# A change to a kernel

A Trainium2 kernel in Tile. Each change is traced through the code before it is run; then its result is given, and at the end why.

## The inputs

From the reference program:

~~~python
D_MODEL = 1024
BATCH = 1
SEQ = 256
DEPTH = 2
GRID_W = 64
CTX_LEN = 256
N_MIXERS = 2
N_MOD = 6
NORM_EPS = 1e-6
POS_BASE = 10000.0
RNN_WIDTH = 1280
RNN_HEADS = 5
RNN_BLOCK = RNN_WIDTH // RNN_HEADS
CONV_WIDTH = 4
CONV_PAD_LEFT = 2
CONV_PAD_RIGHT = CONV_WIDTH - 1 - CONV_PAD_LEFT
LRU_C = 8.0
LAMBDA_MIN = 0.9
LAMBDA_MAX = 0.999
SGU_WIDTH = 2048
SGU_HEADS = 8
SGU_GROUP = SGU_WIDTH // SGU_HEADS
CHUNK = 128
N_EXPERTS = 64
TOP_K = 8
N_GROUPS = 8
TOPK_GROUPS = 4
EXPERTS_PER_GROUP = N_EXPERTS // N_GROUPS
EXPERT_FF = 256
SHARED_FF = 256
ROUTED_SCALE = 2.5
MOE_BLOCK = 128
kernel_name = 'hybrid_rglru_sgu_moe_dit'
_first_inputs = setup_inputs
_narrow_inputs = setup_inputs
~~~

The reference program's inputs, by name, type and shape:

~~~text
x: float32 [1, 256, 1024]
c: float32 [1, 1024]
ctx: float32 [1, 256, 1024]
c_ctx: float32 [1024]
ada_w: float32 [2, 1024, 6144]
ada_b: float32 [2, 6144]
mix_norm_g: float32 [2, 1024]
ffn_norm_g: float32 [2, 1024]
a_w_in: float32 [1, 1024, 2560]
a_conv_w: float32 [1, 4, 1280]
a_conv_b: float32 [1, 1280]
a_gate_r_w: float32 [1, 2, 5, 256, 256]
a_gate_r_b: float32 [1, 2, 1280]
a_gate_i_w: float32 [1, 2, 5, 256, 256]
a_gate_i_b: float32 [1, 2, 1280]
a_lambda: float32 [1, 2, 1280]
a_w_out: float32 [1, 1280, 1024]
b_w_in: float32 [1, 1024, 4096]
b_ln_g: float32 [1, 2048]
b_ln_b: float32 [1, 2048]
b_w_s: float32 [1, 8, 128, 128]
b_b_s: float32 [1, 8, 128]
b_w_out: float32 [1, 2048, 1024]
router_w: float32 [2, 1024, 64]
router_b: float32 [2, 64]
moe_w_gu: float32 [2, 64, 1024, 512]
moe_w_down: float32 [2, 64, 256, 1024]
shared_w_gu: float32 [2, 1024, 512]
shared_w_down: float32 [2, 256, 1024]
final_norm_g: float32 [1024]
~~~

## The kernel

This version passes the check below. Parts that the changes do not touch are left out, as marked.

~~~python
from collections import deque
from contextlib import ExitStack
import numpy as np
import concourse.bass as bass
import concourse.tile as tile
from concourse import mybir
from concourse.bass import ds
F32 = mybir.dt.float32
F32R = mybir.dt.float32r
BF = mybir.dt.bfloat16
I32 = mybir.dt.int32
AF = mybir.ActivationFunctionType
OP = mybir.AluOpType
AX = mybir.AxisListType
P = 128
D = 1024
KD = 8
T = 256
E = 64
NL = 2
# ... lines 21 to 59 stand in the diff
    out = []
    i = 0
    while i < 4:
        n = 1
        while i + n < 4 and units[i + n] == (units[i][0], units[i][1] + 32 * n):
            n += 1
        w = 4 if (n == 4 and i == 0) else 2 if (n >= 2 and i % 2 == 0) else 1
        out.append((units[i][0], units[i][1], 32 * i, 32 * w))
        i += w
    return out
RK, GROUPS = make_plan()
NG = len(GROUPS)
def batch_tiles():
    seen, out = set(), []
    for b in range(NG // 2):
        new = []
        for g in GROUPS[2 * b:2 * b + 2]:
            n = []
            for q, _ in g:
                if q not in seen:
                    seen.add(q)
                    n.append(q)
            new.append(n)
        out.append([(p, q) for n in new for p in range(2) for q in n] + [(2, q) for n in new for q in n])
    return out
BATCH_TILES = batch_tiles()
COLS = {}
def make_consts():
    parts = []
    def put(name, a):
        o = sum(p.shape[1] for p in parts)
        COLS[name] = (o, a.shape[1])
        parts.append(np.ascontiguousarray(a, dtype=np.float32))
    i = np.arange(P)
    put("ident", np.eye(P))
    put("ltri", (i[:, None] < i[None, :]).astype(np.float32))
# ... lines 96 to 105 stand in the diff
    for g, us in enumerate(GROUPS):
        for n, (q, j) in enumerate(us):
            jc[32 * n:32 * n + 32, g] = j + 1 + np.arange(32)
    put("jcol", jc)
    return np.ascontiguousarray(np.concatenate(parts, axis=1))
CONSTS = make_consts()
def make_pe():
    quarter = D // 4
    omega = 1.0 / (np.float32(10000.0) ** (np.arange(quarter, dtype=np.float32) / np.float32(quarter)))
    omega = omega.astype(np.float32)
    def emb(n):
        p = np.arange(n, dtype=np.float32)[:, None] * omega[None, :]
        return np.concatenate([np.sin(p), np.cos(p)], axis=-1)
# ... lines 119 to 121 left out
    return np.ascontiguousarray(np.concatenate(both, axis=1).astype(np.float32))
def prep(i):
    g = {k: np.asarray(v) for k, v in i.items()}
    def col(a):
# ... lines 126 to 129 left out
    o["c"] = col(g["c"])
    o["cc"] = col(g["c_ctx"])
# ... lines 132 to 135 left out
    o["fin_g"] = col(g["final_norm_g"])
    o["a_in"] = g["a_w_in"].reshape(8, P, 10, 2, P).transpose(2, 1, 3, 0, 4).reshape(10, P, 2048)
    o["a_cw"] = g["a_conv_w"].reshape(4, 10, P).transpose(2, 0, 1)
    o["a_cb"] = col(g["a_conv_b"])
# ... lines 140 to 157 left out
    o["m_gu"] = g["moe_w_gu"].reshape(128, 2, 4, P, 512).transpose(0, 1, 3, 2, 4).reshape(128, 2, P, 2048)
    o["m_dn"] = g["moe_w_down"].reshape(128, 2, P, D).transpose(0, 2, 1, 3).reshape(128, P, 2048)
    o["s_gu"] = g["shared_w_gu"].reshape(2, 8, P, 2, 2, P).transpose(0, 3, 2, 4, 1, 5).reshape(2, 2, P, 2048)
    o["s_dn"] = g["shared_w_down"].reshape(2, 2, P, D).transpose(0, 2, 1, 3).reshape(2, P, 2048)
    o = {k: np.ascontiguousarray(v) for k, v in o.items()}
# ... lines 163 to 165 left out
class Stream:
    def __init__(self, nc):
        self.nc = nc
        self.loads, self.tiles, self.where = [], [], []
        self.slots = deque()
        self.freed, self.base, self.taken = set(), 0, 0
        self.ready = {None}
    def grow(self, pool, name, n):
        self.slots.extend([(pool, name)] * n)
        self.pump()
    def shrink(self, pool):
        assert all(w[0] is not pool for w in self.where[self.base:])
        self.slots = deque(x for x in self.slots if x[0] is not pool)
    def add(self, name, fn, need=None):
        self.loads.append((name, fn, need))
    def pump(self):
        while len(self.tiles) < len(self.loads) and self.slots:
            name, fn, need = self.loads[len(self.tiles)]
            if need not in self.ready:
                break
            w = self.slots.popleft()
            t = w[0].tile([P, 2048], F32, name=w[1])
            self.where.append(w)
            self.tiles.append(t)
            fn(t)
    def take(self, name):
        self.pump()
        n = self.reserve(name)
        return n, self.tile(n)
    def reserve(self, name):
        n = self.taken
        self.taken += 1
        assert self.loads[n][0] == name, (self.loads[n][0], name)
        return n
    def tile(self, n):
        self.pump()
        assert n < len(self.tiles), (n, self.loads[n][0])
        return self.tiles[n]
    def free(self, n):
        self.freed.add(n)
        while self.base in self.freed:
            self.slots.append(self.where[self.base])
            self.base += 1
        self.pump()
def build(nc, tc, a, dbg=None):
    es = ExitStack()
    with es:
        pp = es.enter_context(tc.tile_pool(name="pp", bufs=1))
# ... lines 214 to 219 left out
def _body(nc, tc, a, pp, rp, ps, ps1, dr, dbg):
    V, S, G, PE = nc.vector, nc.scalar, nc.gpsimd, nc.tensor
    st = Stream(nc)
    def mm(out, lhsT, rhs, start, stop):
        PE.matmul(out, lhsT, rhs, start=start, stop=stop, skip_group_check=True)
    def mm3(out, wh, wl, xh, xl, start, stop):
        mm(out, wh, xh, start, False)
        mm(out, wh, xl, False, False)
        mm(out, wl, xh, False, stop)
    def bank(shape=(P, 512)):
        return ps.tile(list(shape), F32, name="b")
    def bcast_row(src, n, off=0):
        return bass.AP(tensor=src.tensor, offset=src.offset + off, ap=[[0, P], [1, n]])
    def dump(name, t):
        if dbg and name in dbg:
            nc.sync.dma_start(dbg[name], t)
    def w(name, ap, need=None, parts=None):
        def fn(t):
            if parts is None:
                nc.sync.dma_start(t[:, :ap.shape[-1]], ap)
            else:
                tv = t.rearrange("p (j g c) -> p j g c", j=2, g=2)
                for o, q in enumerate(parts):
                    nc.sync.dma_start(tv[:, :, o, :], q)
        st.add(name, fn, need)
# ... lines 245 to 249 left out
    for h in range(5):
        for e in ["A", 3, "C", 3, "B", 2]:
            if isinstance(e, str):
                plan0.append((e, h))
# ... lines 254 to 256 left out
    assert nf == len(fillers)
    plan0 += [("O", i) for i in range(4)] + [("Q", 0)]
    for kind, i in plan0:
        if kind == "A":
            w("a_in", a["a_in"][5 + i])
        elif kind == "B":
            w("gate", None, parts=[a["a_gr"][i], a["a_gi"][i]])
        elif kind == "C":
            w("a_in", a["a_in"][i])
        elif kind == "O":
            w("a_out", a["a_o1"][i])
        elif kind == "Q":
            w("a_out", a["a_o2"])
        elif kind == "F":
            l, c, k = fillers[i]
# ... lines 272 to 293 stand in the diff
        w("b_v", a["b_v"][i])
    for i in range(8):
        w("b_u", a["b_u"][i])
    for i in range(8):
        w("b_out", a["b_out"][i])
    ffn_loads(1)
    cst = pp.tile([P, CONSTS.shape[1]], F32, name="cst")
    ccs = pp.tile([P, 2, 8], F32, name="ccs")
    S.dma_start(ccs[:, 0, :], a["c"])
    S.dma_start(ccs[:, 1, :], a["cc"])
    xT = pp.tile([P, 8, T], F32, name="xT")
    def small(name, shape, src):
        t = pp.tile([P] + shape, F32, name=name)
        S.dma_start(t, src)
        return t
    C = {k: cst[:, o:o + n] for k, (o, n) in COLS.items()}
    ident = C["ident"]
    adab = pp.tile([P, 2, 6, 8], F32, name="adab")
    mixg = pp.tile([P, 2, 8], F32, name="mixg")
    onesf = pp.tile([P, P], F32, name="onesf")
    V.memset(onesf, 1.0)
# ... lines 315 to 320 left out
    for v in range(2):
        S.activation(out=stat[:, :, v], in_=ccs[:, v, :], func=AF.Silu)
    mod = pp.tile([P, 2, 6, 8], F32, name="mod")
# ... lines 324 to 327 left out
    rs_d = pp.tile([P, 2, P], F32, name="rs_d")
# ... lines 329 to 331 left out
    def late_small():
        later["ffng"] = small("ffng", [2, 8], a["ffn_g"])
        later["fing"] = small("fing", [8], a["fin_g"])
        later["s2"] = pp.tile([P, 8], F32, name="s2")
# ... lines 336 to 340 left out
        S.activation(out=warm_t, in_=warm_t, func=func)
    ada_ps = {}
    def ada_step(l, c, k, tmp):
# ... lines 344 to 346 left out
        n, t = st.take("ada")
        for j in range(4):
            mm(p[32 * j:32 * j + 32, :], stat[:, k, :], t[:, 512 * j:512 * (j + 1)], k == 0, k == 7)
        st.free(n)
        if k == 7:
            r = tmp.tile([P, 16, 32], F32, name="hf", bufs=4)
            V.transpose(out=r.rearrange("p b r -> p (b r)"), in_=p)
            V.tensor_tensor(out=mod[:, l, 2 * c:2 * c + 2, :], in0=r[:, :, 0].rearrange("p (v k) -> p v k", v=2),
# ... lines 355 to 359 left out
        V.scalar_tensor_tensor(out=out, in0=sc, scalar=1.0, in1=g, op0=OP.add, op1=OP.mult)
    def rsqrt(m, n):
# ... lines 362 to 364 left out
        V.tensor_scalar(out=q.bitcast(I32), in0=m.bitcast(I32), scalar1=1, scalar2=None, op0=OP.logical_shift_right)
        V.tensor_scalar(out=h, in0=m, scalar1=-0.5, scalar2=None, op0=OP.mult)
        V.tensor_scalar(out=y.bitcast(I32), in0=q.bitcast(I32), scalar1=-1, scalar2=0x5F3759DF, op0=OP.mult, op1=OP.add)
        cols = [slice(i, i + 1) for i in range(n)]
        for _ in range(3):
# ... lines 370 to 374 left out
    def rstd_of(p, n, out):
        m = pp.tile([P, n], F32, name=f"rs_m{n}")
        for i in range(n):
            V.scalar_tensor_tensor(out=rs_j, in0=p[:, i * P:(i + 1) * P], scalar=1.0 / D, in1=ident, op0=OP.mult, op1=OP.mult,
                                   accum_out=m[:, i:i + 1])
        y = rsqrt(m, n)
        def spread():
            for i in range(n):
                V.tensor_scalar(out=rs_d[:, i % 2, :], in0=ident, scalar1=y[:, i:i + 1], scalar2=None, op0=OP.mult)
                mm(out[:, i * P:(i + 1) * P], onesf, rs_d[:, i % 2, :], i == 0, True)
        return y, spread
    def splitter(tmp, tiles, eng):
        out = []
        def get(q):
            while len(out) < min(q + 3, 4 * len(tiles)):
                i, c = divmod(len(out), 4)
                t = st.tile(tiles[i])[:, 512 * c:512 * c + 512]
                hi = tmp.tile([P, 512], F32R, name="wh", bufs=4)
                lo = tmp.tile([P, 512], F32R, name="wl", bufs=4)
                S.copy(out=hi, in_=t)
                eng(i, c).tensor_tensor(out=lo, in0=t, in1=hi.bitcast(F32), op=OP.subtract)
                out.append((hi, lo))
                if c == 3:
                    st.free(tiles[i])
# ... lines 399 to 402 left out
    class Tail:
        def __init__(self, tmp, l, gain, router):
            self.tmp, self.l, self.gain, self.router = tmp, l, gain, router
            self.p = ps1.tile([P, 512], F32, name="s")
            self.ss = self.p[:, 256:512]
            self.rt = self.p[:, 0:128].rearrange("p (t e) -> p t e", t=2)
            self.sh = self.p[:, 128:192]
            self.first = True
            self.pend = []
            if router:
                rw = later["rw"]
                s2, rws = later["s2"], later["rws"]
                scale_of(s2, mod[:, l, 4, :], later["ffng"][:, l, :])
                V.tensor_tensor(out=rws, in0=rw[:, l], in1=s2.unsqueeze(2).to_broadcast([P, 8, 64]), op=OP.mult)
                for k in range(8):
                    self._mm(self.sh, mod[:, l, 3, k:k + 1].to_broadcast([P, P]), rw[:, l, k, :], k == 7)
            self._mm(self.ss, onesf, epst, False)
        def _mm(self, out, lhsT, rhs, stop):
            mm(out, lhsT, rhs, self.first, stop)
            self.first = False
# ... lines 423 to 428 stand in the diff
        def flush(self):
            for k, q in self.pend:
                if self.router:
                    for tt in range(2):
                        self._mm(self.rt[:, tt, :], xT[:, k, tt * P:(tt + 1) * P], later["rws"][:, k, :], k == 7)
                self._mm(self.ss, onesf, q, k == 7)
            self.pend = []
    def mixer0():
      with tc.tile_pool(name="m0", bufs=1) as mp, tc.tile_pool(name="m0t", bufs=2) as tp:
# ... lines 438 to 446 left out
        pe = tp.tile([P, 272], F32, name="T", bufs=1)
        cx = tp.tile([P, 8, T], F32, name="I", bufs=1)
        nc.sync.dma_start(pe, a["pe"])
        for t, n in ((xT, "x"), (cx, "ctx")):
# ... lines 451 to 455 left out
        st.grow(rp, "wr", RING)
        for t_, n_ in ((cw, "a_cw"), (cb, "a_cb"), (rb_, "a_rb"), (ib_, "a_ib"), (lam, "a_lam")):
            S.dma_start(t_, a[n_])
        for half, e in ((0, pe[:, :16].rearrange("p (k r) -> p k r", k=4).unsqueeze(3).to_broadcast([P, 4, 4, 64])),
                        (1, pe[:, 16:].rearrange("p (k c) -> p k c", k=4).unsqueeze(2).to_broadcast([P, 4, 4, 64]))):
            xv = xT[:, 4 * half:4 * half + 4, :].rearrange("p k (r c) -> p k r c", r=4)
            V.tensor_tensor(out=xv, in0=xv, in1=e, op=OP.add)
        p = bank()
        qx = tp.tile([P, 8, T], F32, name="us", bufs=1)
        qc = [tp.tile([P, 4, T], F32, name="uc", bufs=2) for _ in range(2)]
        for half, src in ((0, xT), (1, cx)):
            mm(p[:, half * T:(half + 1) * T], onesf, epst, half == 0, False)
            for k in (0, 4):
                q = qc[k // 4] if half else qx[:, k:k + 4]
                S.activation(out=q, in_=src[:, k:k + 4, :], func=AF.Square)
                for i in range(4):
                    mm(p[:, half * T:(half + 1) * T], onesf, q[:, i, :], False, k + i == 7)
        rsb = bank()
        _, spread = rstd_of(p, 4, rsb)
# ... lines 475 to 478 left out
        for half, src, dst in ((0, xT, xn), (1, cx, cx)):
            for k in range(8):
                V.tensor_tensor(out=dst[:, k, :], in0=src[:, k, :], in1=rsb[:, half * T:(half + 1) * T], op=OP.mult)
# ... lines 482 to 485 left out
        s2 = mp.tile([P, 2, 10], F32, name="s2")
        S.activation(out=s0, in_=lam, func=AF.Abs)
        S.activation(out=s0, in_=s0, func=AF.Exp, scale=-1.0)
        V.tensor_scalar(out=s1, in0=s0, scalar1=2.0, scalar2=None, op0=OP.add)
        V.reciprocal(out=s1, in_=s1)
        V.tensor_tensor(out=s0, in0=s0, in1=s1, op=OP.mult)
        V.tensor_tensor(out=s1, in0=s0, in1=s0, op=OP.mult)
        nterm = 9
        V.memset(s2, 1.0 / (2 * nterm + 1))
        for i in range(nterm - 1, -1, -1):
            V.tensor_tensor(out=s2, in0=s2, in1=s1, op=OP.mult)
            V.tensor_scalar(out=s2, in0=s2, scalar1=1.0 / (2 * i + 1), scalar2=None, op0=OP.add)
        V.tensor_tensor(out=s2, in0=s2, in1=s0, op=OP.mult)
        V.tensor_scalar(out=s1, in0=lam, scalar1=0.0, scalar2=-2.0, op0=OP.min, op1=OP.mult)
        V.scalar_tensor_tensor(out=nz, in0=s2, scalar=4.0, in1=s1, op0=OP.mult, op1=OP.add)
        V.tensor_scalar(out=nz2, in0=nz, scalar1=-2.0, scalar2=None, op0=OP.mult)
        for t_ in (rb_, ib_):
            V.tensor_scalar(out=t_, in0=t_, scalar1=0.5, scalar2=None, op0=OP.mult)
        V.tensor_copy(out=identb, in_=ident)
        V.tensor_copy(out=ltrib, in_=C["ltri"])
# ... lines 506 to 509 left out
        scale_of(sx, mod[:, 0, 1, :], mixg[:, 0, :])
        scale_of(sc, modc[:, 1, :], mixg[:, 0, :])
        def split_eng(i, c):
            kind, j = plan0[users[i]]
            return G if kind in "ACO" or (kind == "B" and c < 2) else V
        users = [i for i, e in enumerate(plan0) if e[0] != "F"]
        base = st.taken
        wq = splitter(tp, [base + i for i in users], split_eng)
        wq(1)
        for k in range(8):
            for half, src, s_, b_ in ((0, xn, sx, mod[:, 0, 0, :]), (1, cx, sc, modc[:, 0, :])):
                S.activation(out=h0[:, 0, k, half * T:(half + 1) * T], in_=src[:, k, :], func=AF.Identity,
                             scale=s_[:, k:k + 1], bias=b_[:, k:k + 1])
        def h_low(k, f):
            (G if k % 3 == 2 else V).tensor_tensor(out=h0[:, 1, k, :], in0=f.rearrange("p s t -> p (s t)"),
                                                   in1=h0[:, 0, k, :].bitcast(F32), op=OP.subtract)
        fs = []
        for k in range(8):
            f = tp.tile([P, 2, T], F32, name="hf", bufs=4)
            for half, src, s_, b_ in ((0, xn, sx, mod[:, 0, 0, :]), (1, cx, sc, modc[:, 0, :])):
                V.tensor_scalar(out=f[:, half], in0=src[:, k, :], scalar1=s_[:, k:k + 1], scalar2=b_[:, k:k + 1], op0=OP.mult, op1=OP.add)
            fs.append(f)
# ... lines 532 to 535 left out
        def A(h, q):
# ... lines 537 to 539 left out
            def conv(i, p):
# ... lines 541 to 543 left out
                S.activation(out=o, in_=pv, func=AF.Identity, scale=cw[:, 2, ft:ft + 1], bias=cb[:, ft:ft + 1])
# ... lines 545 to 548 left out
                S.copy(out=us[:, 0, i, :], in_=of)
                G.tensor_tensor(out=us[:, 1, i, :], in0=of, in1=us[:, 0, i, :].bitcast(F32), op=OP.subtract)
            ps_ = [bank(), bank()]
# ... lines 552 to 559 left out
        def B(h, q):
            uc, us = ucs.pop(h)
            ta = tp.tile([P, 2, 2, 512], F32, name="T", bufs=1)
# ... lines 563 to 565 left out
            for jt in range(2):
                ft = 2 * h + jt
                for g in range(2):
                    for d in range(2):
                        p = bank()
                        for k in range(2):
                            mm3(p, *cut(wq(q + 2 * jt + g), 2 * d + k), us[:, 0, k, :], us[:, 1, k, :], k == 0, k == 1)
                        S.activation(out=(ta, ti)[g][:, jt, d, :], in_=p, func=AF.Tanh, scale=0.5, bias=(rb_, ib_)[g][:, d, ft:ft + 1])
                for d in range(2):
                    n1, n2 = nz[:, d, ft:ft + 1], nz2[:, d, ft:ft + 1]
                    S.activation(out=te[:, jt, d, :], in_=ta[:, jt, d, :], func=AF.Tanh, scale=n1, bias=n1)
                    S.activation(out=ta[:, jt, d, :], in_=ta[:, jt, d, :], func=AF.Exp, scale=n2, bias=n2)
                uv = uc[:, jt].rearrange("p s t -> p (s t)").unsqueeze(1).to_broadcast([P, 2, 512])
# ... lines 579 to 582 left out
            held.append(lambda: B_end(h, y, ta, te, ti))
        def B_end(h, y, ta, te, ti):
            S.activation(out=te, in_=te, func=AF.Sqrt, scale=-0.25)
# ... lines 586 to 598 left out
            if h < 4:
                done.append(h)
            else:
                gated(h)
        def Cg(i, q):
            p = bank()
# ... lines 605 to 610 left out
        held, done = [], []
        def release():
            while held:
                held.pop()()
        def gated(h):
            yv, gv = ys.pop(h), gs.pop(h)
            hi, lo = (z[:, 2 * h:2 * h + 2, :] for z in (zh, zl))
            V.tensor_tensor(out=yv, in0=yv, in1=gv, op=OP.mult)
            (G if h < 4 else V).tensor_copy(out=hi, in_=yv)
            (G if h < 4 else V).tensor_tensor(out=lo, in0=yv, in1=hi.bitcast(F32), op=OP.subtract)
        def O(i, q):
            ob[i] = bank()
# ... lines 623 to 628 left out
        def Q(_, q):
# ... lines 630 to 639 left out
        for i, (kind, j) in enumerate(plan0):
            if kind == "F":
# ... lines 642 to 645 left out
            if kind == "O" and j == 0:
                tail = Tail(tp, 0, mod[:, 0, 2, :], True)
                warm(AF.Silu)
            n = st.reserve({"A": "a_in", "C": "a_in", "B": "gate", "O": "a_out", "Q": "a_out"}[kind])
            {"A": A, "B": B, "C": Cg, "O": O, "Q": Q}[kind](j, 4 * users.index(n - base))
            if kind == "C":
                if j == 1:
                    late_small()
                while done:
                    gated(done.pop())
        tail.flush()
        return tail
    def mixer1(tail):
      rsb = bank()
      rstd_of(tail.ss, 2, rsb)[1]()
      with tc.tile_pool(name="m1", bufs=1) as mp, tc.tile_pool(name="m1t", bufs=2) as tp:
# ... lines 662 to 665 left out
        scale_of(s_, mod[:, 1, 1, :], mixg[:, 1, :])
        f = u.rearrange("p a (k t) -> p (a k) t", t=T)
        def low(k):
            V.scalar_tensor_tensor(out=h1[:, 1, k, :], in0=f[:, k, :], scalar=mod[:, 1, 0, k:k + 1],
                                   in1=h1[:, 0, k, :].bitcast(F32), op0=OP.add, op1=OP.subtract)
        for k in range(8):
            V.scalar_tensor_tensor(out=f[:, k, :], in0=xT[:, k, :], scalar=s_[:, k:k + 1], in1=rsb[:, :T], op0=OP.mult, op1=OP.mult)
            S.activation(out=h1[:, 0, k, :], in_=f[:, k, :], func=AF.Identity, bias=mod[:, 1, 0, k:k + 1])
# ... lines 674 to 681 left out
        base = st.taken
        names = ["b_v"] * 8 + ["b_u"] * 8 + ["b_out"] * 8
        assert [st.reserve(n) for n in names] == list(range(base, base + 24))
        wq = splitter(tp, list(range(base, base + 24)), lambda i, c: V)
# ... lines 686 to 690 left out
        def proj(c, dst, after):
            pb = [bank(), bank()]
            for k in range(8):
                wts = wq(8 * c + k)
                for tt in range(2):
                    mm3(pb[tt], *(h1[:, x, k, tt * P:(tt + 1) * P] for x in range(2)), *wts, k == 0, k == 7)
            for tt in range(2):
                o = dst[:, tt, 512 * (c % 4):512 * (c % 4) + 512]
                S.activation(out=o, in_=pb[tt], func=AF.Gelu_apprx_tanh)
# ... lines 700 to 702 left out
        for tt in range(2):
            V.bn_aggr(out=mv[:, tt, :], in_=bst[:, tt].rearrange("p c s -> p (c s)"))
        V.tensor_scalar(out=vr, in0=mv[:, :, 1], scalar1=EPS, scalar2=None, op0=OP.add)
        rv = rsqrt(vr, 2)
        def ln_chunk(c):
            cs = slice(512 * c, 512 * c + 512)
# ... lines 709 to 712 left out
            for tt in range(2):
                o = v[:, tt, cs]
                V.tensor_scalar(out=o, in0=o, scalar1=mv[:, tt, 0:1], scalar2=rv[:, tt:tt + 1], op0=OP.subtract, op1=OP.mult)
                G.tensor_tensor(out=o, in0=o, in1=lg, op=OP.mult)
                G.tensor_tensor(out=o, in0=o, in1=lb, op=OP.add)
# ... lines 718 to 722 left out
        def spatial(c, tt):
            p = bank()
            for i in range(2):
                g = 2 * c + i
                mm(p[:, 256 * i:256 * i + 256], ws[:, g, :], v[:, tt, 256 * g:256 * g + 256], i == 0, True)
# ... lines 728 to 733 left out
        def turn(c, tt, z):
            p = bank()
            for j in range(4):
                PE.transpose(p[:, j * P:(j + 1) * P], z[:, j * P:(j + 1) * P], ident)
            pv = p.rearrange("p (j t) -> p j t", j=4)
            hi = zh[:, 4 * c:4 * c + 4, tt * P:(tt + 1) * P]
            S.copy(out=hi, in_=pv)
            V.tensor_tensor(out=zl[:, 4 * c:4 * c + 4, tt * P:(tt + 1) * P], in0=pv, in1=hi.bitcast(F32), op=OP.subtract)
        pend = []
        for c in range(4):
            for tt in range(2):
                pend.append((c, tt, spatial(c, tt)))
                if len(pend) > 2:
                    turn(*pend.pop(0))
        for x in pend:
            turn(*x)
        warm(AF.Silu)
        tl = Tail(tp, 1, mod[:, 1, 2, :], True)
        for dt in range(8):
            p = bank()
            for f in range(16):
                mm3(p[:, :T], *cut(wq(64 + 4 * dt + f // 4), f % 4), zh[:, f, :], zl[:, f, :], f == 0, f == 15)
            tl.flush()
            tl.add(dt, p[:, :T])
        tl.flush()
        return tl
    def moe(l, tail):
      rsb = bank()
      rstd, spread = rstd_of(tail.ss, 2, rsb)
      with tc.tile_pool(name=f"e{l}", bufs=1) as mp, tc.tile_pool(name=f"e{l}t", bufs=2) as tp:
        rb, s2 = later["rb"], later["s2"]
        csh = mp.tile([P, 64], F32, name="csh")
        V.tensor_copy(out=csh, in_=tail.sh)
        sc = mp.tile([P, 2, 64], F32, name="sc")
        for tt in range(2):
            V.scalar_tensor_tensor(out=sc[:, tt, :], in0=tail.rt[:, tt, :], scalar=rstd[:, tt:tt + 1], in1=csh, op0=OP.mult, op1=OP.add)
# ... lines 770 to 800 stand in the diff
        for tt in range(2):
            for g in range(8):
                V.max(out=gm[:, tt, g, :], in_=sel[:, tt, 8 * g:8 * g + 8])
        gs = mp.tile([P, 2, 8], F32, name="gs")
        V.tensor_tensor(out=gs, in0=gm[:, :, :, 0], in1=gm[:, :, :, 1], op=OP.add)
        m8 = mp.tile([P, 2, 8], F32, name="m8")
        for tt in range(2):
# ... lines 808 to 810 left out
        for tt in range(2):
            V.match_replace(out=kp[:, tt, :], in_to_replace=m8[:, tt, :], in_values=gs[:, tt, :], imm_value=-3e38)
        V.tensor_scalar(out=kp, in0=kp, scalar1=-2e38, scalar2=None, op0=OP.is_le)
        neg = mp.tile([P, 2, 8], F32, name="neg")
        V.tensor_scalar(out=neg, in0=kp, scalar1=1e30, scalar2=-1e30, op0=OP.mult, op1=OP.add)
        selv = sel.rearrange("p t (g e) -> p (t g) e", g=8)
        V.tensor_tensor(out=selv, in0=selv, in1=kp.rearrange("p t g -> p (t g)").unsqueeze(2).to_broadcast([P, 16, 8]), op=OP.mult)
        V.tensor_tensor(out=selv, in0=selv, in1=neg.rearrange("p t g -> p (t g)").unsqueeze(2).to_broadcast([P, 16, 8]), op=OP.add)
        m8b = mp.tile([P, 2, 8], F32, name="m8b")
        mk = mp.tile([P, 2, 64], F32, name="mk")
        for tt in range(2):
            V.max(out=m8b[:, tt, :], in_=sel[:, tt, :])
            V.match_replace(out=mk[:, tt, :], in_to_replace=m8b[:, tt, :], in_values=sel[:, tt, :], imm_value=-3e38)
# ... lines 824 to 831 stand in the diff
        for tt in range(2):
            mm(ncol, mb[:, tt].rearrange("p c e -> p (c e)"), onesb[:, 0:1], tt == 0, tt == 1)
        for tt in range(2):
            mm(nrow, onesb, mb[:, tt, 0, :], False, tt == 1)
        mm(pos[:, 0, :], ltrib, mb[:, 0, 0, :], False, True)
        mm(pos[:, 1, :], ltrib, mb[:, 1, 0, :], False, False)
        mm(pos[:, 1, :], onesb, mb[:, 0, 0, :], False, True)
        ag = mp.tile([P, 2, 128], F32, name="ag")
        gsum = mp.tile([P, 2], F32, name="gsum")
        nc_ = mp.tile([P, 1], F32, name="nc_")
        kc = mp.tile([P, 1], F32, name="kc")
        V.tensor_scalar(out=kc, in0=ncol, scalar1=64.0, scalar2=C["kcol"], op0=OP.mult, op1=OP.add)
        kr = mp.tile([P, 64], F32, name="kr")
        V.scalar_tensor_tensor(out=kr, in0=nrow, scalar=64.0, in1=C["krow"], op0=OP.mult, op1=OP.add)
        junk = mp.tile([P, 128], F32, name="junk")
        rank = mp.tile([P, 1], F32, name="rank")
# ... lines 848 to 854 stand in the diff
        V.tensor_scalar(out=order, in0=po[0:1, 0:64], scalar1=float(64 * l), scalar2=None, op0=OP.add)
        orders[l] = order
        st.ready.add(("order", l))
        V.tensor_copy(out=nc_, in_=ncol)
        V.scalar_tensor_tensor(out=ag[:, :, 0:64], in0=pos, scalar=1.0, in1=mk, op0=OP.add, op1=OP.mult)
        for tt in range(2):
            V.scalar_tensor_tensor(out=ag[:, tt, 64:], in0=sc[:, tt, :], scalar=1.0, in1=mk[:, tt, :],
                                   op0=OP.mult, op1=OP.mult, accum_out=gsum[:, tt:tt + 1])
        V.reciprocal(out=gsum, in_=gsum)
# ... lines 864 to 870 stand in the diff
        agt = mp.tile([P, T], F32, name="agt")
        V.tensor_copy(out=agt, in_=pt[:, :T])
        cape = mp.tile([P, 1], F32, name="cape")
# ... lines 874 to 880 stand in the diff
        V.tensor_copy(out=aqt, in_=p1[:, :T])
        for tt in range(2):
# ... lines 883 to 890 stand in the diff
        V.tensor_copy(out=flag, in_=pf[0:1, 0:1])
        xt = mp.tile([P, 2, 2, D], F32R, name="xt")
        for tt in range(2):
            for half in range(2):
                p = bank()
                for k in range(4):
                    PE.transpose(p[:, k * P:(k + 1) * P], hT[:, 4 * half + k, tt * P:(tt + 1) * P], ident)
                hi = xt[:, 0, tt, 512 * half:512 * half + 512]
                S.copy(out=hi, in_=p)
                V.tensor_tensor(out=xt[:, 1, tt, 512 * half:512 * half + 512], in0=p, in1=hi.bitcast(F32), op=OP.subtract)
        Ss, STs, xgs, gts = {}, {}, {}, {}
        def build_s(b):
            s = tp.tile([P, 2, 256], F32R, name="S", bufs=3)
            Ss[b] = s
            for i in range(2):
                for q, j, o, wd in runs(GROUPS[2 * b + i]):
                    for tt in range(2):
                        G.tensor_scalar(out=s[:, tt, i * P + o:i * P + o + wd], in0=C["iota1"][:, j:j + wd],
                                        scalar1=agq[:, tt, q:q + 1], scalar2=None, op0=OP.is_equal)
        def gather(b, half):
            if half == 0:
                xgs[b] = tp.tile([P, 8, 256], F32, name="xg", bufs=2)
            xg, s = xgs[b], Ss[b]
            for d2 in range(2 * half, 2 * half + 2):
                p = bank()
                for i in range(2):
                    for n in range(4):
                        mm(p[:, 256 * i:256 * i + 256], xt[:, n // 2, n % 2, (2 * d2 + i) * P:(2 * d2 + i + 1) * P], s[:, n % 2, :], n == 0, n == 3)
                o = xg[:, 2 * d2:2 * d2 + 2, :].rearrange("p a s -> p (a s)")
                if d2 % 2:
                    S.copy(out=o, in_=p)
                else:
                    V.tensor_copy(out=o, in_=p)
        def slot_side(g):
            s = Ss[g // 2]
            p = bank()
            rr = runs(GROUPS[g])
            for q, j, o, wd in rr:
                mm(p[o:o + wd, :T], identb[:, q:q + 1].to_broadcast([P, wd]), aqt, True, True)
# ... lines 930 to 932 left out
            p = bank()
            for q, j, o, wd in rr:
                for tt in range(2):
                    mm(p[o:o + wd, 0:1], s[:, tt, (g % 2) * P + o:(g % 2) * P + o + wd].bitcast(F32), agq[:, tt, 64 + q:65 + q], tt == 0, tt == 1)
# ... lines 937 to 941 left out
        for g, us in enumerate(GROUPS):
            for q, _ in us:
                last_use[q] = g
        hts, ys = {}, {}
        def take_batch(b):
            for part, q in BATCH_TILES[b]:
                wt.setdefault(q, [None] * 3)[part] = st.reserve(f"m{part}")
        def gate_up(g):
            xg = xgs[g // 2]
            b0 = (g % 2) * P
            p = bank()
            rr = runs(GROUPS[g])
            for k in range(8):
                for q, j, o, wd in rr:
                    mm(p[o:o + wd, :], xg[:, k, b0 + o:b0 + o + wd], st.tile(wt[q][k // 4])[:, 512 * (k % 4):512 * (k % 4) + 512], k == 0, k == 7)
                if k % 4 == 3:
                    for q in sorted({u[0] for u in GROUPS[g]}):
                        if last_use[q] == g:
                            st.free(wt[q][k // 4])
            h = tp.tile([P, 256], F32, name="h", bufs=3)
            S.activation(out=h, in_=p[:, :256], func=AF.Silu)
            V.tensor_tensor(out=h, in0=h, in1=p[:, 256:], op=OP.mult)
            hts[g] = h
        def flip(g):
            h = hts[g]
            p = bank()
            for k in range(2):
                PE.transpose(p[:, k * P:(k + 1) * P], h[:, k * P:(k + 1) * P], ident)
            o = tp.tile([P, 2, P], F32, name="ht", bufs=3)
            S.copy(out=o, in_=p[:, :256].rearrange("p (k s) -> p k s", k=2))
            hts[g] = o
        def down(g):
            o_ = hts.pop(g)
            rr = runs(GROUPS[g])
            y = tp.tile([P, 2, D], F32R, name="Y", bufs=2)
            for c in range(2):
                p = bank()
                for k in range(2):
                    for q, j, o, wd in rr:
                        mm(p[o:o + wd, :], o_[:, k, o:o + wd], st.tile(wt[q][2])[:, 1024 * k + 512 * c:1024 * k + 512 * c + 512], k == 0, k == 1)
                hi = y[:, 0, 512 * c:512 * c + 512]
                S.activation(out=hi, in_=p, func=AF.Copy, scale=gts[g])
# ... lines 984 to 986 left out
            for q in sorted({u[0] for u in GROUPS[g]}):
                if last_use[q] == g:
                    st.free(wt[q][2])
        def scatter(b):
            for d2 in range(4):
                p = bank()
                for i in range(2):
# ... lines 994 to 1019 stand in the diff
                build_s(b + 1)
            take_batch(b)
            gate_up(g0)
            slot_side(g0)
            slot_side(g1)
            if b:
                scatter(b - 1)
            gate_up(g1)
            flip(g0)
            if b + 1 < NB:
                gather(b + 1, 0)
            down(g0)
            flip(g1)
            if b + 1 < NB:
# ... lines 1034 to 1040 stand in the diff
            mm(pg[0:64, :T], ident[:, 64:128], agt, True, True)
            lgt = tp.tile([P, T], F32, name="h", bufs=3)
            V.tensor_scalar(out=lgt[0:64, :], in0=agt[0:64, :], scalar1=cape[0:64, :], scalar2=None, op0=OP.is_gt)
            V.tensor_tensor(out=lgt[0:64, :], in0=lgt[0:64, :], in1=pg[0:64, :T], op=OP.mult)
# ... lines 1045 to 1063 stand in the diff
                        p = bank()
                        for k in range(8):
                            mm(p[:, :T], ws_[k // 4][:, 512 * (k % 4) + f * P:512 * (k % 4) + f * P + P], hT[:, k, :], k == 0, k == 7)
                        pq.append(p)
                    S.activation(out=hh[:, j, :], in_=pq[0][:, :T], func=AF.Silu)
                    V.tensor_tensor(out=hh[:, j, :], in0=hh[:, j, :], in1=pq[1][:, :T], op=OP.mult)
                    V.tensor_tensor(out=hh[:, j, :], in0=hh[:, j, :], in1=gr, op=OP.mult)
                ws_.append(tp.tile([P, 2048], F32, name="xg", bufs=2))
                nc.sync.dma_start(ws_[2], a["m_dn"][ds(r + 64 * l, 1)].rearrange("o p f -> (o p) f"))
                for dt in range(8):
# ... lines 1074 to 1087 stand in the diff
        dump("x1", xT)
        tail = mixer1(tail)
        dump("x2", xT)
        tail = moe(1, tail)
        st.shrink(rx)
    with tc.tile_pool(name="fin", bufs=1) as tp:
        rsb = bank()
        rstd_of(tail.ss, 2, rsb)[1]()
        o = tp.tile([P, 8, T], F32, name="o")
        for k in range(8):
            V.scalar_tensor_tensor(out=o[:, k, :], in0=xT[:, k, :], scalar=later["fing"][:, k:k + 1], in1=rsb[:, :T],
# ... lines 1099 to 1101 left out
    assert st.taken == len(st.loads)
def kernel(**inputs):
# ... lines 1104 to 1107 left out
    aps = {k: nc.dram_tensor("in_" + k, v.shape, mybir.dt.from_np(v.dtype), kind="ExternalInput").ap()
           for k, v in arrays.items()}
    aps["out"] = nc.dram_tensor("out", (P, 8, T), F32, kind="ExternalOutput").ap()
    with tile.TileContext(nc) as tc:
        build(nc, tc, aps)
    r = run_bass_kernel_spmd(nc, [{"in_" + k: v for k, v in arrays.items()}], core_ids=[0])
    o = r.results[0]["out"]
    return np.ascontiguousarray(o.transpose(2, 1, 0).reshape(1, T, D))
~~~

## The check

Each version is built for the chip and then run in the instruction-level simulator with its race detector on. The run must end, and the outputs must be finite and agree with the reference within bounds. A version can fail by a data race, a semaphore race, a deadlock, NaN or inf, wrong values, a read of memory that it has not written, or a refusal by the build. The simulator fills memory that was never written with NaN and refuses most reads of bytes that still belong to an earlier tile. Tile gives a tile its slot at its first write; tiles of one tag take their slots in the order in which the code first writes them, while other ready work may be reordered; a deadlock over slots is found when the kernel is built.

## Change 1, to the kernel above

~~~diff
--- before.py
+++ after.py
@@ -21,39 +21,27 @@
 EPS = 1e-6
 RING = 8
 EXTRA = 3
-UNITS = [8, 6, 6, 6, 5] + [4] * 4 + [3] * 4 + [2] * 18 + [1] * 33
+NAT = 3
+UNITS = [0, 6, 6, 5, 5] + [4] * 4 + [3] * 5 + [2] * 20 + [1] * 27 + [0] * NAT
+KINDS = {"a": (6, 1, 1), "b": (5, 3), "c": (4, 2, 1, 1), "d": (3, 1, 2, 1, 1), "e": (2, 2, 2, 1, 1), "f": (2, 2, 2, 2)}
+BATCHES = "bdacedcecadbcef"
 def make_plan():
     by = {}
     for r, u in enumerate(UNITS):
         by.setdefault(u, []).append(r)
-    def one(u):
-        r = by[u].pop(0)
-        return [(r, 32 * i) for i in range(u)]
-    def batch(kind):
-        if kind == 1:
-            return [one(8)]
-        if kind == 2:
-            return [one(5), one(3)]
-        if kind == 3:
-            return [one(6), one(1), one(1)]
-        if kind == 4:
-            return [one(4), one(2), one(1), one(1)]
-        if kind == 6:
-            return [one(2), one(1), one(1), one(2), one(1), one(1)]
-        if kind == 50:
-            return [one(3), one(1), one(2), one(1), one(1)]
-        return [one(2), one(2), one(2), one(1), one(1)]
+    order = [0]
     groups = []
-    for kind in [1, 50, 3, 5, 4, 6, 2, 50, 4, 3, 5, 4, 50, 3, 4, 5]:
-        units = [u for x in batch(kind) for u in x]
+    for kind in BATCHES:
+        units = []
+        for u in KINDS[kind]:
+            r = by[u].pop(0)
+            order.append(r)
+            units += [(r, 32 * i) for i in range(u)]
         assert len(units) == 8
         groups += [units[:4], units[4:]]
-    assert not any(by.values())
-    order = []
-    for g in groups:
-        for r, _ in g:
-            if r not in order:
-                order.append(r)
+    assert not any(v for u, v in by.items() if u)
+    order += list(range(E - NAT, E))
+    assert sorted(order) == list(range(E))
     pos = {r: q for q, r in enumerate(order)}
     return order, [[(pos[r], j) for r, j in g] for g in groups]
 def runs(units):
@@ -96,10 +84,11 @@
     put("blk", (i[:, None] // 64 == i[None, :] // 64).astype(np.float32))
     put("iota1", np.broadcast_to(np.arange(1, 257), (P, 256)))
     put("rk", np.broadcast_to(np.array(RK + RK), (P, 128)))
-    caps = np.array([32 * UNITS[r] for r in RK])
+    caps = np.array([32 * UNITS[r] or T for r in RK])
     put("cap", np.broadcast_to(caps, (P, 64)))
-    put("krow", np.broadcast_to(63 - np.arange(64), (P, 64)))
-    put("kcol", (63 - i % 64)[:, None])
+    key = 63 - np.arange(64) - 32768 * (np.arange(64) < NAT)
+    put("krow", np.broadcast_to(key, (P, 64)))
+    put("kcol", key[i % 64][:, None])
     put("ecol", (i % 64)[:, None])
     put("eps", np.full((P, 1), EPS))
     jc = np.zeros((P, NG))
@@ -272,22 +261,26 @@
             w("ada", a["ada_w"][l, c, k])
     orders = {}
     def moe_loads(l):
-        for b in range(NG // 2):
-            for part, q in BATCH_TILES[b]:
-                def fn(t, q=q, part=part, l=l):
-                    if part == 0:
-                        orders[l, q] = nc.sync.value_load(orders[l][0:1, q:q + 1], min_val=64 * l, max_val=64 * l + 63)
-                    e = orders[l, q]
-                    if part < 2:
-                        src = a["m_gu"][ds(e, 1), part]
-                    else:
-                        src = a["m_dn"][ds(e, 1)]
-                    nc.sync.dma_start(t, src.rearrange("o p f -> (o p) f"))
-                st.add(f"m{part}", fn, ("order", l))
+        for part, q in [(0, 0), (1, 0), (2, 0)] + [x for b in BATCH_TILES for x in b]:
+            def fn(t, q=q, part=part, l=l):
+                if part == 0:
+                    orders[l, q] = nc.sync.value_load(orders[l][0:1, q:q + 1], min_val=64 * l, max_val=64 * l + 63)
+                e = orders[l, q]
+                if part < 2:
+                    src = a["m_gu"][ds(e, 1), part]
+                else:
+                    src = a["m_dn"][ds(e, 1)]
+                nc.sync.dma_start(t, src.rearrange("o p f -> (o p) f"))
+            st.add(f"m{part}", fn, ("order", l))
     def ffn_loads(l):
         for i in range(2):
             w("s_gu", a["s_gu"][l, i])
+        for e in range(NAT):
+            for i in range(2):
+                w("n_gu", a["m_gu"][64 * l + e, i])
         w("s_dn", a["s_dn"][l])
+        for e in range(NAT):
+            w("n_dn", a["m_dn"][64 * l + e])
         moe_loads(l)
     ffn_loads(0)
     for i in range(8):
@@ -423,6 +416,8 @@
         def add(self, dt, y):
             V.scalar_tensor_tensor(out=xT[:, dt, :], in0=y, scalar=self.gain[:, dt:dt + 1], in1=xT[:, dt, :],
                                    op0=OP.mult, op1=OP.add)
+            self.square(dt)
+        def square(self, dt):
             q = self.tmp.tile([P, T], F32, name="gl", bufs=2)
             S.activation(out=q, in_=xT[:, dt, :], func=AF.Square)
             self.pend.append((dt, q))
@@ -770,31 +765,61 @@
         S.activation(out=sc, in_=sc, func=AF.Tanh, scale=0.5)
         spread()
         V.tensor_scalar(out=sc, in0=sc, scalar1=0.5, scalar2=0.5, op0=OP.mult, op1=OP.add)
-        rkeep = mp.tile([P, 2], F32, name="rkeep")
         rsc = mp.tile([P, T], F32, name="rsc")
         S.copy(out=rsc, in_=rsb[:, :T])
         hT = tp.tile([P, 8, T], F32, name="Y", bufs=2)
-        def make_h(t, r):
-            for k in range(8):
-                G.tensor_tensor(out=t[:, k, :], in0=xT[:, k, :], in1=r, op=OP.mult)
-                S.activation(out=t[:, k, :], in_=t[:, k, :], func=AF.Identity, scale=s2[:, k:k + 1], bias=mod[:, l, 3, k:k + 1])
-        make_h(hT, rsc)
+        for k in range(8):
+            G.tensor_tensor(out=hT[:, k, :], in0=xT[:, k, :], in1=rsc, op=OP.mult)
+            S.activation(out=hT[:, k, :], in_=hT[:, k, :], func=AF.Identity, scale=s2[:, k:k + 1], bias=mod[:, l, 3, k:k + 1])
         dump(f"hf{l}", hT)
-        acc = mp.tile([P, 8, T], F32, name="acc")
-        hs = mp.tile([P, 2, T], F32, name="hs")
-        sn = [st.take("s_gu"), st.take("s_gu")]
-        sv = [t.rearrange("p (f k c) -> p f k c", f=2, k=8) for _, t in sn]
-        shp = {}
-        def shared(j, k0, k1):
-            if k0 == 0:
-                shp[j] = [bank(), bank()]
-            for k in range(k0, k1):
-                for x in range(2):
-                    mm(shp[j][x][:, :T], sv[x][:, j, k, :], hT[:, k, :], k == 0, k == 7)
-            if k1 == 8:
-                S.activation(out=hs[:, j, :], in_=shp[j][0][:, :T], func=AF.Silu)
-        def shared_mul(j):
-            V.tensor_tensor(out=hs[:, j, :], in0=hs[:, j, :], in1=shp[j][1][:, :T], op=OP.mult)
+        def into_x(d, y):
+            V.scalar_tensor_tensor(out=xT[:, d, :], in0=y, scalar=mod[:, l, 5, d:d + 1], in1=xT[:, d, :], op0=OP.mult, op1=OP.add)
+        ups = deque()
+        hs = mp.tile([P, NAT + 2, 2, T], F32, name="hs")
+        def dense(n, wt_of, done):
+            def step(j, k0, p):
+                if k0 == 0:
+                    p += [bank(), bank()]
+                for k in range(k0, k0 + 2):
+                    for x in range(2):
+                        mm(p[x][:, :T], wt_of(x, j, k), hT[:, k, :], k == 0, k == 7)
+                if k0 == 6:
+                    S.activation(out=hs[:, n, j, :], in_=p[0][:, :T], func=AF.Silu)
+                    ups.insert(min(1, len(ups)), lambda: V.tensor_tensor(out=hs[:, n, j, :], in0=hs[:, n, j, :], in1=p[1][:, :T], op=OP.mult))
+                    if j:
+                        done()
+            for j in range(2):
+                p = []
+                ups.extend([lambda j=j, k0=k0, p=p: step(j, k0, p) for k0 in range(0, 8, 2)])
+        def up(n=1):
+            for _ in range(n):
+                if ups:
+                    ups.popleft()()
+        def expert(n, names):
+            ns = [st.reserve(x) for x in names]
+            dense(n, lambda x, j, k: st.tile(ns[k // 4])[:, 512 * (k % 4) + 256 * x + 128 * j:512 * (k % 4) + 256 * x + 128 * j + 128],
+                  lambda: [st.free(i) for i in ns])
+        sn = [st.reserve("s_gu") for _ in range(2)]
+        dense(0, lambda x, j, k: st.tile(sn[x])[:, 1024 * j + 128 * k:1024 * j + 128 * k + 128], lambda: [st.free(i) for i in sn])
+        for e in range(NAT):
+            expert(1 + e, ["n_gu"] * 2)
+        def gate_row(n, col):
+            p = bank()
+            mm(p[:, :T], col.to_broadcast([P, P]), agt, True, True)
+            V.tensor_tensor(out=hs[:, n], in0=hs[:, n], in1=p[:, :T].unsqueeze(1).to_broadcast([P, 2, T]), op=OP.mult)
+        def dense_down(first, ns):
+            for d2 in range(4):
+                p = bank()
+                for i in range(2):
+                    d = 2 * d2 + i
+                    for m, n in enumerate(ns):
+                        for k in range(2):
+                            mm(p[:, 256 * i:256 * i + 256], st.tile(n)[:, 1024 * k + d * P:1024 * k + d * P + P], hs[:, first + m, k, :],
+                               m == 0 and k == 0, m == len(ns) - 1 and k == 1)
+                for i in range(2):
+                    into_x(2 * d2 + i, p[:, 256 * i:256 * i + 256])
+            for n in ns:
+                st.free(n)
         sel = mp.tile([P, 2, 64], F32, name="sel")
         V.tensor_tensor(out=sel, in0=sc, in1=rb[:, l, :].unsqueeze(1).to_broadcast([P, 2, 64]), op=OP.add)
         gm = mp.tile([P, 2, 8, 8], F32, name="gm")
@@ -824,8 +849,7 @@
         V.tensor_scalar(out=mk, in0=mk, scalar1=-2e38, scalar2=None, op0=OP.is_le)
         mb = mp.tile([P, 2, 2, 64], BF, name="mb")
         V.tensor_copy(out=mb, in_=mk.unsqueeze(2).to_broadcast([P, 2, 2, 64]))
-        V.tensor_copy(out=rkeep, in_=rstd)
-        shared(0, 0, 4)
+        up(2)
         pc = bank()
         pos = pc[:, 0:128].rearrange("p (t e) -> p t e", t=2)
         nrow, ncol = pc[:, 128:192], pc[:, 192:193]
@@ -848,7 +872,7 @@
         V.scalar_tensor_tensor(out=junk[:, :64], in0=kr, scalar=kc, in1=onesf[:, :64], op0=OP.is_gt, op1=OP.mult, accum_out=rank)
         pb = mp.tile([P, 128], F32, name="pb")
         V.scalar_tensor_tensor(out=pb, in0=C["rk"], scalar=rank, in1=C["blk"], op0=OP.is_equal, op1=OP.mult)
-        shared(0, 4, 6)
+        up()
         po = bank()
         mm(po[0:1, 0:64], C["ecol"][0:64, :], pb[0:64, 0:64], True, True)
         order = mp.tile([1, 64], I32, name="order")
@@ -864,7 +888,7 @@
         for tt in range(2):
             V.tensor_scalar(out=ag[:, tt, 64:], in0=ag[:, tt, 64:], scalar1=gsum[:, tt:tt + 1], scalar2=2.5, op0=OP.mult, op1=OP.mult)
         dump(f"ag{l}", ag)
-        shared(0, 6, 8)
+        up(2)
         pt = bank()
         for tt in range(2):
             PE.transpose(pt[:, tt * P:(tt + 1) * P], ag[:, tt, :], ident)
@@ -874,7 +898,7 @@
         V.scalar_tensor_tensor(out=junk[:, :64], in0=pb[:, :64], scalar=1.0, in1=C["cap"], op0=OP.mult, op1=OP.mult, accum_out=cape)
         over = mp.tile([P, 1], F32, name="over")
         V.tensor_tensor(out=over, in0=nc_, in1=cape, op=OP.is_gt)
-        shared(1, 0, 2)
+        up()
         p1, p2 = bank(), bank()
         mm(p1[:, :T], pb, agt, True, True)
         aqt = mp.tile([P, T], BF, name="aqt")
@@ -883,8 +907,7 @@
             mm(p2[:, tt * P:(tt + 1) * P], agt[:, tt * P:(tt + 1) * P], pb, tt == 0, True)
         agq = mp.tile([P, 2, 128], F32, name="agq")
         V.tensor_copy(out=agq, in_=p2[:, :T].rearrange("p (t q) -> p t q", t=2))
-        shared_mul(0)
-        shared(1, 2, 4)
+        up()
         pf = bank()
         mm(pf[0:1, 0:1], over[0:64, :], onesf[0:64, 0:1], True, True)
         flag = mp.tile([1, 1], I32, name="flag")
@@ -994,26 +1017,22 @@
                     for n in range(4):
                         g = 2 * b + n // 2
                         mm(p[:, 256 * i:256 * i + 256], ys[g][:, n % 2, (2 * d2 + i) * P:(2 * d2 + i + 1) * P], STs[g], n == 0, n == 3)
-                av = acc[:, 2 * d2:2 * d2 + 2, :].rearrange("p a t -> p (a t)")
-                V.tensor_tensor(out=av, in0=av, in1=p, op=OP.add)
+                for i in range(2):
+                    into_x(2 * d2 + i, p[:, 256 * i:256 * i + 256])
         NB = NG // 2
         build_s(0)
-        shared(1, 4, 8)
-        shared_mul(1)
-        for n, _ in sn:
-            st.free(n)
+        up(4)
         gather(0, 0)
         gather(0, 1)
-        n, t = st.take("s_dn")
-        tv = t.rearrange("p (k d) -> p k d", k=2)
-        for d2 in range(4):
-            p = bank()
-            for i in range(2):
-                for k in range(2):
-                    mm(p[:, 256 * i:256 * i + 256], tv[:, k, (2 * d2 + i) * P:(2 * d2 + i + 1) * P], hs[:, k, :], k == 0, k == 1)
-            S.copy(out=acc[:, 2 * d2:2 * d2 + 2, :].rearrange("p a t -> p (a t)"), in_=p)
-        st.free(n)
-        dump(f"sh{l}", acc)
+        up(len(ups) + 2)
+        for e in range(NAT):
+            gate_row(1 + e, ident[:, 64 + e:65 + e])
+        dense_down(0, [st.reserve("s_dn")] + [st.reserve("n_dn") for _ in range(NAT)])
+        expert(NAT + 1, ["m0", "m1"])
+        up(len(ups) + 2)
+        gate_row(NAT + 1, pb[:, 64:65])
+        dense_down(NAT + 1, [st.reserve("m2")])
+        dump(f"sh{l}", xT)
         for b in range(NB):
             g0, g1 = 2 * b, 2 * b + 1
             if b + 1 < NB:
@@ -1034,7 +1053,6 @@
                 gather(b + 1, 1)
             down(g1)
         scatter(NB - 1)
-        dump(f"acc{l}", acc)
         fv = nc.values_load(flag[0:1, 0:1], min_val=0, max_val=64)
         with tc.If(fv > 0):
             pg = bank()
@@ -1045,19 +1063,22 @@
             scr = dr.tile([64, T], F32, name=f"scr{l}")
             nc.sync.dma_start(scr, lgt[0:64, :])
             hT = tp.tile([P, 8, T], F32, name="Y", bufs=2)
-            rs2 = bank()
-            for i in range(2):
-                V.tensor_scalar(out=rs_d[:, i, :], in0=ident, scalar1=rkeep[:, i:i + 1], scalar2=None, op0=OP.mult)
-                mm(rs2[:, i * P:(i + 1) * P], onesf, rs_d[:, i, :], i == 0, True)
-            V.tensor_copy(out=rsc, in_=rs2[:, :T])
-            make_h(hT, rsc)
+            for tt in range(2):
+                for half in range(2):
+                    c = slice(512 * half, 512 * half + 512)
+                    z = tp.tile([P, 512], F32, name="xg", bufs=2)
+                    V.tensor_tensor(out=z, in0=xt[:, 0, tt, c].bitcast(F32), in1=xt[:, 1, tt, c].bitcast(F32), op=OP.add)
+                    p = bank()
+                    for k in range(4):
+                        PE.transpose(p[:, k * P:(k + 1) * P], z[:, k * P:(k + 1) * P], ident)
+                    V.tensor_copy(out=hT[:, 4 * half:4 * half + 4, tt * P:(tt + 1) * P], in_=p.rearrange("p (k t) -> p k t", k=4))
             with tc.For_i(0, E, 1) as r:
                 ws_ = [tp.tile([P, 2048], F32, name="xg", bufs=2) for _ in range(2)]
                 for i in range(2):
                     nc.sync.dma_start(ws_[i], a["m_gu"][ds(r + 64 * l, 1), i].rearrange("o p f -> (o p) f"))
                 gr = tp.tile([P, T], F32, name="h", bufs=3)
                 nc.sync.dma_start(gr, scr[ds(r, 1), :].to_broadcast([P, T]))
-                hh = tp.tile([P, 2, T], F32, name="hh", bufs=1)
+                hh = hs[:, 0]
                 for j in range(2):
                     pq = []
                     for f in (j, 2 + j):
@@ -1074,14 +1095,13 @@
                     p = bank()
                     for k in range(2):
                         mm(p[:, :T], ws_[2][:, 1024 * k + dt * P:1024 * k + dt * P + P], hh[:, k, :], k == 0, k == 1)
-                    V.tensor_tensor(out=acc[:, dt, :], in0=acc[:, dt, :], in1=p[:, :T], op=OP.add)
-        tl = Tail(tp, l, mod[:, l, 5, :], False)
+                    into_x(dt, p[:, :T])
+        tl = Tail(tp, l, None, False)
         for dt in range(8):
-            tl.add(dt, acc[:, dt, :])
+            tl.square(dt)
             tl.flush()
         return tl
     tail = mixer0()
-    dump("x0", xT)
     with tc.tile_pool(name="rx", bufs=EXTRA) as rx:
         st.grow(rx, "wx", EXTRA)
         tail = moe(0, tail)
~~~

### Trace

1. Hunks in order:
   - `UNITS`, `KINDS`, `BATCHES`, `make_plan`: new rank plan.
   - Constants `cap`, `krow`, `kcol`.
   - `moe_loads` and `ffn_loads`: stream order, names `n_gu`, `n_dn`.
   - `Tail.add` split into `add` and `square`.
   - `moe` head: `acc`, `rkeep`, `make_h`, `shared` removed; `hs` becomes `[P, 5, 2, T]`; adds queue `ups`, `dense`, `up`, `expert`, `gate_row`, `dense_down`.
   - `up(...)` calls placed between the router's pieces.
   - `scatter` adds into `xT` through `into_x`.
   - The block after `build_s(0)`: drains `ups`, runs the dense downs.
   - Fallback `If`: `hT` rebuilt from `xt`, `hh = hs[:, 0]`.
   - Final `Tail` squares only.

2. Plan. `UNITS` has 5+4+5+20+27+3 = 64 entries. The string has b2 d3 a2 c4 e3 f1 = 15 batches. Sixes used: 2. Fives: 2. Fours: 4. Threes: 2+3 = 5. Twos: 4+3+9+4 = 20. Ones: 4+8+9+6 = 27. Each matches its supply, so the asserts hold. `order` has 1+60+3 = 64 entries and `NG` is 30. Position 0 is rank 0 and appears in no group.

3. Ranking. Does a subtraction of 32768 mix the orders? The largest ordinary key is 64*256+63 = 16447, so the three fixed experts always have negative keys and take ranks 61 to 63. All values are exact in fp32. Their capacity is T = 256, which no count exceeds. This place closes.

4. Stream. Load order per layer: `s_gu` x2, `n_gu` x6, `s_dn`, `n_dn` x3, then m0, m1, m2 of q=0, then the batches. The reservations follow the same order, so `reserve` does not assert. Slots are 8+3 = 11. The largest batches, kinds d and e, have 15 tiles: `gate_up(g1)` reads offsets up to 9 after offsets 0 to 3 were freed, and the m2 tiles come after base 10. These fit.

5. Weight indices. `m_gu` is laid out as k//4, partition, k%4, 512 columns; the slice `512 * (k % 4) + 256 * x + 128 * j` stays inside it, gate at x=0 and up at x=1. `s_gu` is partition, j, k, c; `1024 * j + 128 * k` agrees with the old `sv`. Closed.

6. Space. `hs` takes 5*2*256*4 = 10240 bytes a partition. The removed `acc` (8192), old `hs` (2048) and `hh` (2048) come to 12288. The total shrinks.

7. The queue `ups`. `dense` appends 8 steps: j in 0, 1 and k0 in 0, 2, 4, 6. Shared plus three experts gives 32 steps. A step with k0 == 6 writes `hs[:, n, j, :]` by Silu and inserts one multiply with `ups.insert(min(1, len(ups)), ...)`, so it runs after the next step. Calls before the drain: `up(2)`, `up()`, `up(2)`, `up()`, `up()`, `up(4)`, which is 11 pops. By hand: shared k0=0, 2, 4, 6 (multiply queued), j1 k0=0, multiply, j1 k0=2, 4, 6 (multiply queued), expert 1 j0 k0=0, multiply. That is 9 steps and 2 multiplies; 23 steps remain in the queue.

8. Banks during those pops. Two partial-sum banks are held, with `pc`, `po`, `pt` or `p1, p2` beside them: about four live, no more than the old `shared` held. The pool size is left out, but the live count does not grow.

9. The drain `up(len(ups) + 2)`. Does it empty the queue? `range(n)` is fixed at 23+2 = 25. The remaining work is 23 steps plus one multiply for each of the six (expert, j) pairs, 29 pops. Executed:
   - Pops 1-10: e1 k2, k4, k6, j1k0, mul, j1k2, k4, k6, e2 j0k0, mul.
   - Pops 11-20: the same for e2, ending with e3 j0k0, mul.
   - Pops 21-25: e3 k2, k4, k6, j1k0, mul.

   Left undone: e3 j1 k0=2, 4, 6 and its last multiply. The deque holds 23+5-25 = 3 entries, with the fourth not inserted yet. The `+ 2` would cover exactly one expert's two multiplies, but `NAT` is 3.

10. Consequence. Expert e3 writes `hs` index n = 3. The Silu for j = 1, which is the only first writer of `hs[:, 3, 1, :]`, sits in the unexecuted step k0 == 6. The next lines are `gate_row(1 + e, ident[:, 64 + e:65 + e])` for e = 0..2. At e = 2 the Vector instruction is `tensor_tensor(out=hs[:, n], in0=hs[:, n], ...)` with n = 3, which reads both j halves. Does something else write half 1 earlier? `hs` is a fresh tile of pool `e0` with no memset, and index 3 is written only through `dense(3, ...)`. The bytes read were never written under this tile. No semaphore can cover it, since the writer comes later in the code.

11. Further on, `dense_down(0, ...)` uses `hs[:, first + m, k, :]` with first + m = 3 and k = 1, so the matmuls take the same bytes as moving operand into every `d`, and `into_x` puts the sum in `xT`.

12. The second drain. `expert(NAT + 1, ["m0", "m1"])` adds 8, so the deque is 11 long and `up(13)` runs. The work is 11 steps and three multiplies, 14 pops. The last multiply of expert 4, j = 1, never runs, so q=0's up projection is missing from that half. That would be a finite fault of its own, later in program order. The late free of e3's two tiles keeps `base` back: 2 + 4 + 3 tiles still fit 11 slots, so no assertion in `tile` is raised.

13. Remaining places. In the fallback, `hT` is rebuilt by adding the hi and lo parts of `xt` and transposing back; the source is written for all tt and half. `hh = hs[:, 0]` is written before its reads. `Tail(..., None, False)` never uses `gain`, since only `square` and `flush` are called. `into_x` takes one PSUM input and one SBUF input on Vector, legal by the Trainium skill's PSUM page.

14. Weighing. The unwritten read at `gate_row(3)` in layer 0 occurs on every schedule and precedes the missing multiply of step 12. NaN or another tile's bytes would follow downstream, but the first fault met should be the read itself. The forecast is a read of `hs[:, 3, 1, :]` that nothing has written.

Verdict before the run: it reads memory that it has not written, or goes out of bounds (chance of passing: 3 in 100).

### Result

The version read memory that it had not written, or went out of bounds.

~~~text
RuntimeError: Attempt to read data for sbuf tensor hs_2467 (id: 357) accessed memory that's potentially conflicting with
  - zh_103 (line 434, 
~~~

## Trying a fix

Steps 9 and 10 found it: `hs_2467` (id 357) is the tile read, `zh_103` the earlier owner of its bytes; the text is cut after line 434. Both drains must run until `ups` is empty, which also mends step 12's lost multiply.

~~~diff
--- before.py
+++ after.py
@@ -1025,10 +1025,12 @@
         gather(0, 0)
         gather(0, 1)
-        up(len(ups) + 2)
+        while ups:
+            up()
         for e in range(NAT):
             gate_row(1 + e, ident[:, 64 + e:65 + e])
         dense_down(0, [st.reserve("s_dn")] + [st.reserve("n_dn") for _ in range(NAT)])
         expert(NAT + 1, ["m0", "m1"])
-        up(len(ups) + 2)
+        while ups:
+            up()
         gate_row(NAT + 1, pb[:, 64:65])
         dense_down(NAT + 1, [st.reserve("m2")])
~~~

Each loop ends, since a step adds at most one multiply: 29 pops, then 14. Every half of `hs` is then written and multiplied before its gate, and all gate-up tiles are freed. Live banks stay near four, because each multiply follows the next step. The patch adds no tile. What remains is a fault hidden behind the first, in the left-out pool sizes or the router's new ranks; that risk is small. Chance of passing: 85 in 100.

The patched version passed the check.

The passing run bears out the cause; the patched version was not run on a chip. The patch cures the fault and gives up nothing. Both drains must empty the queue, but only the first had to be edited: once the first is emptied, the second has 8 steps and 2 multiplies, which `up(len(ups) + 2)` covers. So "then 14" should be 10, and "each multiply follows the next step" fails for each drain's last. `+ 2 * NAT` in the first would also give 29.

## Why change 1 failed

The rule that decides the case is that the simulator refuses most reads of bytes that still belong to an earlier tile, this one among them; it comes from the stated check. That the reading instruction is the `gate_row` multiply is likely, since the message does not name it. Before the change, `shared(j, k0, k1)` was called with written-out ranges up to 8 for both j, and `shared_mul` for both, before the matmuls read `hs`.

A chip would be harmed too, by the code alone: stale bytes enter `xT` through `into_x`, and what that half of the expert's hidden values should add is never applied. Not run.

The trace in hindsight. The forecast was right. Steps 9 and 10 decided it, and the recount agrees.

Step 8 is false in "Two partial-sum banks are held". The third early call, `up(2)`, runs k0 = 6 of j = 0 and k0 = 0 of j = 1 before the multiply. The `p[1]` of j = 0 and both banks of j = 1 are then live, three, and `pt` makes four; the `p[0]` of j = 0 had its last use in the Silu. The older code reached five, with `p1, p2` beside three, so the step's conclusion stands. Its pool size was left out.

Step 12 names a second fault, q = 0's lost multiply. It is real in the failing version, but it follows from the three left-over steps. In the patched version the first loop leaves none over, so it is gone whichever form the second drain has.

Step 3 gives the largest ordinary key as 16447. An ordinary expert has index 3 or more, so its key is at most 64*256+60 = 16444; the conclusion on the order stands.

To carry over. When a change drains a work queue by a count taken before the loop, and queued items insert further items, either drain until the queue is empty or count all items, including the inserted ones, for the actual number of blocks; where the count falls short, check which buffer the left-over items would have written first.
